# Dense FFN down projection: tensor-engine loop order for the second output half, with the last group's residual adds and the pooling layer's row norms interleaved on the vector engine

A Trainium2 kernel in raw Bass, reviewed for correctness before it was run.

## The reference

~~~python
import jax, jax.numpy as jnp
from jax import lax
import numpy as np
D_MODEL = 1024
BATCH = 1
SEQ = 512
DEPTH = 2
N_MIXERS = 2
N_HEADS = 8
QK_NOPE_DIM = 128
QK_ROPE_DIM = 64
V_HEAD_DIM = 128
Q_LORA_RANK = 512
KV_LORA_RANK = 256
ROPE_THETA = 10000.0
Q_BLOCK = 128
POOL_WINDOWS = (2, 4, 8, 16)
N_POOL_GROUPS = len(POOL_WINDOWS)
POOL_GROUP_DIM = D_MODEL // N_POOL_GROUPS
D_FF_DENSE = 2688
N_EXPERTS = 8
TOP_K = 2
D_FF_EXPERT = 1344
MOE_BLOCK = 256
RMS_EPS = 1e-6
N_MLA_LAYERS = (DEPTH + 1) // 2
N_POOL_LAYERS = DEPTH // 2
kernel_name = "hybrid_mla_pool_moe_decoder"
def rms_norm(x, g):
    xf = x.astype(jnp.float32)
    y = xf * lax.rsqrt(jnp.mean(xf * xf, axis=-1, keepdims=True) + RMS_EPS)
    return (y * g.astype(jnp.float32)).astype(x.dtype)
def rope_tables(positions):
    inv_freq = ROPE_THETA ** (-jnp.arange(0, QK_ROPE_DIM, 2, dtype=jnp.float32) / QK_ROPE_DIM)
    ang = positions.astype(jnp.float32)[..., None] * inv_freq
    return jnp.cos(ang), jnp.sin(ang)
def apply_rope(x, cos, sin):
    xf = x.astype(jnp.float32)
    x1, x2 = jnp.split(xf, 2, axis=-1)
    return jnp.concatenate([x1 * cos - x2 * sin, x2 * cos + x1 * sin], axis=-1).astype(x.dtype)
def mla(h, cos, sin, w_down, q_norm, w_uq, kv_norm, w_ukv, w_o):
    B, S, _ = h.shape
    down = h @ w_down
    c_q, c_kv, k_rope = jnp.split(down, [Q_LORA_RANK, Q_LORA_RANK + KV_LORA_RANK], axis=-1)
    q = (rms_norm(c_q, q_norm) @ w_uq).reshape(B, S, N_HEADS, QK_NOPE_DIM + QK_ROPE_DIM)
    q_nope, q_rope = q[..., :QK_NOPE_DIM], q[..., QK_NOPE_DIM:]
    q_rope = apply_rope(q_rope, cos[:, :, None, :], sin[:, :, None, :])
    k_rope = apply_rope(k_rope, cos, sin)
    kv = (rms_norm(c_kv, kv_norm) @ w_ukv).reshape(B, S, N_HEADS, QK_NOPE_DIM + V_HEAD_DIM)
    k_nope, v = kv[..., :QK_NOPE_DIM], kv[..., QK_NOPE_DIM:]
    scale = (QK_NOPE_DIM + QK_ROPE_DIM) ** -0.5
    q_nope = q_nope * scale
    q_rope = q_rope * scale
    outs = []
    for i in range(S // Q_BLOCK):
        q0, q1 = i * Q_BLOCK, (i + 1) * Q_BLOCK
        s = (jnp.einsum('bqhd,bkhd->bhqk', q_nope[:, q0:q1], k_nope[:, :q1])
             + jnp.einsum('bqhr,bkr->bhqk', q_rope[:, q0:q1], k_rope[:, :q1]))
        mask = jnp.arange(q0, q1)[:, None] >= jnp.arange(q1)[None, :]
        s = jnp.where(mask, s.astype(jnp.float32), -jnp.inf)
        p = jax.nn.softmax(s, axis=-1).astype(v.dtype)
        outs.append(jnp.einsum('bhqk,bkhd->bqhd', p, v[:, :q1]))
    o = jnp.concatenate(outs, axis=1).reshape(B, S, N_HEADS * V_HEAD_DIM)
    return o @ w_o
def multiscale_pool(h, pool_w, pool_scale):
    B, S, D = h.shape
    hf = h.astype(jnp.float32)
    t = jnp.arange(1, S + 1, dtype=jnp.float32)
    groups = []
    for g, w in enumerate(POOL_WINDOWS):
        hg = hf[..., g * POOL_GROUP_DIM:(g + 1) * POOL_GROUP_DIM]
        cs = jnp.cumsum(hg, axis=1)
        cs_lag = jnp.pad(cs[:, :S - w], ((0, 0), (w, 0), (0, 0)))
        cnt = jnp.minimum(t, float(w))[None, :, None]
        groups.append((cs - cs_lag) / cnt - hg)
    z = jnp.stack(groups, axis=2).astype(h.dtype)
    y = jnp.einsum('bsgc,gcd->bsgd', z, pool_w).reshape(B, S, D)
    return y * pool_scale
def swiglu(h, w_gate, w_up, w_down):
    return (jax.nn.silu(h @ w_gate) * (h @ w_up)) @ w_down
def moe_swiglu(h, router, w_gate, w_up, w_down):
    B, S, D = h.shape
    N = B * S
    NK = N * TOP_K
    xf = h.reshape(N, D)
    logits = (xf @ router).astype(jnp.float32)
    top_v, top_i = lax.top_k(logits, TOP_K)
    gates = jax.nn.softmax(top_v, axis=-1)
    flat_e = top_i.reshape(-1).astype(jnp.int32)
    flat_tok = jnp.arange(NK, dtype=jnp.int32) // TOP_K
    flat_g = gates.reshape(-1)
    order = jnp.argsort(flat_e)
    sorted_e = flat_e[order]
    counts = jnp.bincount(flat_e, length=N_EXPERTS).astype(jnp.int32)
    padded = (counts + MOE_BLOCK - 1) // MOE_BLOCK * MOE_BLOCK
    pad_end = jnp.cumsum(padded)
    pad_start = pad_end - padded
    start = jnp.cumsum(counts) - counts
    rank = jnp.arange(NK, dtype=jnp.int32) - start[sorted_e]
    dest = pad_start[sorted_e] + rank
    n_blocks = -(-NK // MOE_BLOCK) + N_EXPERTS
    P = n_blocks * MOE_BLOCK
    buf_tok = jnp.zeros((P,), jnp.int32).at[dest].set(flat_tok[order])
    buf_gate = jnp.zeros((P,), jnp.float32).at[dest].set(flat_g[order])
    block_e = jnp.clip(jnp.searchsorted(pad_end, jnp.arange(n_blocks, dtype=jnp.int32) * MOE_BLOCK,
                                        side='right'), 0, N_EXPERTS - 1).astype(jnp.int32)
    xb = xf[buf_tok].reshape(n_blocks, MOE_BLOCK, D)
    def expert_block(args):
        xblk, e = args
        return swiglu(xblk, w_gate[e], w_up[e], w_down[e])
    yb = lax.map(expert_block, (xb, block_e)).reshape(P, D)
    y = jnp.zeros((N, D), h.dtype).at[buf_tok].add(yb * buf_gate[:, None].astype(yb.dtype))
    return y.reshape(B, S, D)
def setup_inputs(seed: int = 0) -> dict:
    key = jax.random.key(seed)
    ks = iter(jax.random.split(key, 32))
    def w(shape, fan_in):
        return jax.random.normal(next(ks), shape, jnp.float32) * (fan_in ** -0.5)
    def gain(shape):
        return 1.0 + 0.05 * jax.random.normal(next(ks), shape, jnp.float32)
    LA, LB = N_MLA_LAYERS, N_POOL_LAYERS
    x = jax.random.normal(next(ks), (BATCH, SEQ, D_MODEL), jnp.float32)
    positions = (jnp.arange(SEQ, dtype=jnp.int32)[None, :]
                 + jax.random.randint(next(ks), (BATCH, 1), 0, 1024, dtype=jnp.int32))
    return {
        "x": x,
        "positions": positions,
        "attn_norm": gain((DEPTH, D_MODEL)),
        "ffn_norm": gain((DEPTH, D_MODEL)),
        "mla_w_down": w((LA, D_MODEL, Q_LORA_RANK + KV_LORA_RANK + QK_ROPE_DIM), D_MODEL),
        "mla_q_norm": gain((LA, Q_LORA_RANK)),
        "mla_w_uq": w((LA, Q_LORA_RANK, N_HEADS * (QK_NOPE_DIM + QK_ROPE_DIM)), Q_LORA_RANK),
        "mla_kv_norm": gain((LA, KV_LORA_RANK)),
        "mla_w_ukv": w((LA, KV_LORA_RANK, N_HEADS * (QK_NOPE_DIM + V_HEAD_DIM)), KV_LORA_RANK),
        "mla_w_o": w((LA, N_HEADS * V_HEAD_DIM, D_MODEL), N_HEADS * V_HEAD_DIM),
        "pool_w": w((LB, N_POOL_GROUPS, POOL_GROUP_DIM, POOL_GROUP_DIM), POOL_GROUP_DIM),
        "pool_scale": gain((LB, D_MODEL)),
        "ffn_w_gate": w((LA, D_MODEL, D_FF_DENSE), D_MODEL),
        "ffn_w_up": w((LA, D_MODEL, D_FF_DENSE), D_MODEL),
        "ffn_w_down": w((LA, D_FF_DENSE, D_MODEL), D_FF_DENSE),
        "moe_router": w((LB, D_MODEL, N_EXPERTS), D_MODEL),
        "moe_w_gate": w((LB, N_EXPERTS, D_MODEL, D_FF_EXPERT), D_MODEL),
        "moe_w_up": w((LB, N_EXPERTS, D_MODEL, D_FF_EXPERT), D_MODEL),
        "moe_w_down": w((LB, N_EXPERTS, D_FF_EXPERT, D_MODEL), D_FF_EXPERT),
        "final_norm": gain((D_MODEL,)),
    }
def reference(x, positions, attn_norm, ffn_norm, mla_w_down, mla_q_norm, mla_w_uq, mla_kv_norm,
              mla_w_ukv, mla_w_o, pool_w, pool_scale, ffn_w_gate, ffn_w_up, ffn_w_down,
              moe_router, moe_w_gate, moe_w_up, moe_w_down, final_norm):
    h = x
    cos, sin = rope_tables(positions)
    for layer in range(DEPTH):
        a = layer // 2
        hn = rms_norm(h, attn_norm[layer])
        if layer % N_MIXERS == 0:
            h = h + mla(hn, cos, sin, mla_w_down[a], mla_q_norm[a], mla_w_uq[a], mla_kv_norm[a],
                        mla_w_ukv[a], mla_w_o[a])
        else:
            h = h + multiscale_pool(hn, pool_w[a], pool_scale[a])
        hn = rms_norm(h, ffn_norm[layer])
        if layer % 2 == 0:
            h = h + swiglu(hn, ffn_w_gate[a], ffn_w_up[a], ffn_w_down[a])
        else:
            h = h + moe_swiglu(hn, moe_router[a], moe_w_gate[a], moe_w_up[a], moe_w_down[a])
    return rms_norm(h, final_norm)
_drawn_inputs = setup_inputs
def setup_inputs(seed=0):
    import zlib
    import numpy as np
    out = dict(_drawn_inputs(seed))
    spreads = {}
    factors = {'mla_q_norm': 2.741}
    for name, (base, spread) in spreads.items():
        noise = np.random.default_rng([zlib.crc32(name.encode()), seed]).standard_normal(out[name].shape)
        drawn = base * np.exp(spread * noise) if base else spread * noise
        out[name] = __import__('jax').numpy.asarray(drawn.astype(out[name].dtype))
    for name, factor in factors.items():
        out[name] = (out[name] * factor).astype(out[name].dtype)
    return out
~~~

## The kernel before

This version passed the check below.

Parts that the change does not touch are left out, as marked.

~~~python
from contextlib import ExitStack
import concourse.bass as bass
import numpy as np
from concourse import mybir
F32 = mybir.dt.float32
F32R = mybir.dt.float32r
BF16 = mybir.dt.bfloat16
I32 = mybir.dt.int32
ACT = mybir.ActivationFunctionType
ALU = mybir.AluOpType
AX = mybir.AxisListType
P = 128
D = 1024
S = 512
T = S // P
KD = D // P
H = 8
NOPE = 128
ROPE = 64
VD = 128
QR = 512
KVR = 256
DOWN = QR + KVR + ROPE
FF = 2688
FT = FF // P
FG = 3
FI = FT // FG
E = 8
FE = 1344
FEF = FE // P
FTAIL = FE - FEF * P
WINDOWS = (2, 4, 8, 16)
WMAX = max(WINDOWS)
GD = D // len(WINDOWS)
EPS = 1e-6
SCALE = (NOPE + ROPE) ** -0.5
NEG = -1e30
THETA = 10000.0
C = 144
CH = C // 2
NARROW = 128
JMAX = E + 2 * S // (C + 1) + 1
NJ = JMAX + 1
XZERO = -(-(JMAX + 2) * C // (FI * FG))
XROWS = FI * FG * XZERO
YPIECES = 2 * (FI - 2)
YZERO = -(-(JMAX - E) * C // YPIECES)
ZP = CH
MACTS = FEF + 1
AHEAD = 8
JUNITS = 3 * FEF + 2
NCOL = (512, 512, FE - 1024)
NU = 18
RAWS = 9
HIS = 6
GU_END = (4, 8, 14)
GU_AT = (0, 4, 10)
DN_AT = (8, 14, 16)
ROUND = 1.5 * 2.0 ** 23
TWO_PI = (6.28125, 0.00193500518798828125, 2 * np.pi - 6.28125 - 0.00193500518798828125)
PI_IN = 3.1415925
UNIT = 1024
SLOTS = 8
STAGES = 8
STAGES_OWN = 6
# ... lines 66 to 113 left out
def trunk(nc, a, out):
    plan = plan_weights()
    with ExitStack() as ctx:
        base = {}
        def sb(name, shape, dt=F32):
            t = ctx.enter_context(nc.sbuf_tensor(name, shape, dt))
# ... lines 120 to 123 left out
        def sem(name):
            return ctx.enter_context(nc.semaphore(name))
        bank = [ctx.enter_context(nc.psum_tensor(f"bank{b}", [P, 512], F32)) for b in range(8)]
# ... lines 127 to 186 left out
        f_hi, f_lo = (m[:, 0:FG * S].rearrange("p (k s) -> p k s", k=FG) for m in (act_hi_mem, act_lo_mem))
        def view(at, n, k=None):
            v = scratch[:, at:at + n]
            return v if k is None else v.rearrange("p (k n) -> p k n", k=k)
# ... lines 191 to 241 left out
        xbuf = nc.dram_tensor("xbuf", (XROWS, D), F32, kind="Internal").ap()
        ybuf = nc.dram_tensor("ybuf", (JMAX * C, D), F32, kind="Internal").ap()
# ... lines 244 to 373 left out
        def _(sp):
# ... lines 375 to 429 left out
            before_last = sp.value_load(table[0:1, NJ + 3:NJ + 4], min_val=1, max_val=JMAX - 1)
            def expert_job(job, final=False):
                e = sp.value_load(table[0:1, bass.ds(job + 1, 1)], min_val=0, max_val=E - 1)
                if not final:
# ... lines 434 to 493 left out
        def _(pool):
# ... lines 495 to 519 left out
            pool.dma_start(router[:, :, :], a["moe_router"][0].rearrange("(k p) e -> p k e", p=P),
                           allow_slow_non_contiguous=True).then_inc(router_landed, 16)
            g.iota(iota_e[:, :], [[1, E]], base=0, channel_multiplier=0, allow_small_or_imprecise_dtypes=True
                   ).then_inc(iotas_ready, 1)
# ... lines 524 to 531 left out
            for n, w in enumerate(WINDOWS):
                g.tensor_scalar(band0[:, n, :], band0[:, n, :], float(w), None, ALU.min).then_inc(counts_ready, 1)
            pool.wait_ge(counts_inv, 1)
            for n, w in enumerate(WINDOWS):
# ... lines 536 to 558 left out
            for i in range(FI):
                for j in range(FG):
                    if j == 0:
                        pool.wait_ge(prod_ready, i * FG + 2)
                    elif j == 2 and i < FI - 1:
                        pool.wait_ge(h_ffn, i * 8 + 4)
                    at = (i * FG + j) * XZERO
                    pool.dma_start(xbuf[at:at + XZERO, :], zero_rows[0:XZERO, :]).then_inc(zero_stored, 16)
# ... lines 567 to 575 left out
            pool.wait_ge(placed, 1)
            pool.wait_ge(zero_stored, 16 * (FI * FG + YPIECES + E - 2))
            for c in range(2 * T):
                pool.indirect_dma_start(out=xbuf, out_offset=bass.IndirectOffsetOnAxis(ap=dest[:, c:c + 1], axis=0),
                                        in_=xn[:, c % T, :], in_offset=None).then_inc(scattered, 16)
            pool.wait_ge(scattered, 16 * 2 * T)
            pool.sem_inc(yn_free, 1)
# ... lines 583 to 622 left out
        def _(act):
# ... lines 624 to 629 left out
            def split(name, j, i=0, job=0, n=UNIT, parts=P):
                st, sl = plan.stage(name, j), plan.slot(name, j, i)
                act.wait_ge(landed[st], plan.landed(name, j, i, job))
                s.copy(w_hi[0:parts, sl, 0:n], stage(st)[0:parts, 0:n]).then_inc(weight_hi, 1)
            def norm_std(q, t):
                link(s.activation(xn[:, t, :], h[:, t, :], ACT.Square, scale=D ** -0.5, accum_out=sumsq[:, q:q + 1]))
# ... lines 636 to 642 left out
            act.dma_start(posi[:, :], a["positions"].rearrange("o (t p) -> p (o t)", p=P),
                          allow_slow_non_contiguous=True).then_inc(pos_landed, 16)
            act.dma_start(freq, a["rope_freq"].partition_broadcast(P).rearrange("p o d -> p (o d)")
                          ).then_inc(freq_landed, 16)
# ... lines 647 to 662 left out
            def c_hi(t):
# ... lines 664 to 666 left out
                s.copy(kr_hi[:, tok], bank[3][:, 2 * P:3 * P])
                s.copy(ckvT_hi[:, :, tok], bank[3][:, 0:2 * P].rearrange("p (k n) -> p k n", k=2)).then_inc(cT_hi, 1)
            x_std(0)
            for k in range(2):
# ... lines 671 to 774 left out
            for t in range(T):
                if t == T - 1:
                    ffn_split(0)
                    norm_hi(T + 2, 2)
                    ffn_split(1)
                act.wait_ge(h_attn, t + 1)
                norm_std(T + t, t)
                if 0 < t < T - 1:
# ... lines 783 to 786 left out
            def ffn_act(i, j):
                act.wait_ge(gu_done, i * FG + j + 1)
                s.activation(f_silu[:, j % 2, :], bank[2 * (j % 2)][:, :], ACT.Silu).then_inc(silu_ready, 1)
                act.wait_ge(prod_ready, i * FG + j + 1)
                s.copy(f_hi[:, j, :], f_act[:, j % 2, :]).then_inc(act_hi, 1)
            def ffn(i, following):
                ffn_act(i, 0)
                for j in range(4, 9):
# ... lines 795 to 805 left out
            ffn(FI - 1, last_splits)
            act.wait_ge(zero_stored, 16 * (FI * FG + YPIECES + E - 2))
            for t in range(T):
                act.wait_ge(h_ffn, 8 * (FI - 1) + 4 + t + 1)
                norm_std(2 * T + t, t)
            for d in range(KD):
# ... lines 812 to 828 left out
            def unit_hi(u, n):
# ... lines 830 to 832 left out
                s.copy(u_hi[u % HIS][0:rows, 0:size], u_raw[u % RAWS][0:rows, 0:size]).then_inc(n_hi, 1)
            def expert_job(job, final=False):
                used = job * JUNITS + AHEAD
                def silu(par, count):
# ... lines 837 to 863 left out
                for b in range(2):
                    last = s.copy(yn[:, 0, b * 512:b * 512 + 512], bank[4 + b][0:CH, :])
                last.then_inc(n_y_left if final else y_ready, 1)
            with act.Fori(0, before_last) as job:
                expert_job(job)
            expert_job(before_last, final=True)
            unit_hi(3, 0)
            unit_hi(4, 0)
            act.dma_start(gain, gains["final"].partition_broadcast(P).rearrange("p o d -> p (o d)")).then_inc(final_landed, 16)
            narrow = act.value_load(table[0:1, NJ + 2:NJ + 3], min_val=1, max_val=JMAX)
            def narrow_job(n):
# ... lines 875 to 926 left out
        def _(pe):
            t_ = nc.tensor
            def mm3(dst, st_hi, st_lo, mv_hi, mv_lo, start, stop, check=False):
                t_.matmul(dst, st_lo, mv_hi, start=start, stop=False, skip_group_check=check)
                t_.matmul(dst, st_hi, mv_lo, start=False, stop=False, skip_group_check=check)
# ... lines 932 to 939 left out
            def norm_T(q, t, banks=(0, 1)):
# ... lines 941 to 944 left out
                transposes(xn[:, t, :], banks).then_inc(xnT_done, 1)
            def tok(t):
                return slice(t * P, (t + 1) * P)
            def down(t, between=None):
                pe.wait_ge(xnT_lo, t + 1)
                if t >= 2:
                    pe.wait_ge(c_ready, t - 1)
                b = 4 + 2 * (t % 2)
                def part(k, half):
                    lo, hi = ((0, QR), (QR, DOWN))[half]
                    sl = weights("down", k)
# ... lines 956 to 1001 left out
            def wkv(part, pair, k):
                m = (w_hi, w_lo)[part][:, plan.slot("pair", 1, pair), :].rearrange("p (k h n) -> p k h n", k=2, h=2)
                return m[:, k]
            def q_head(pair, hd, first=False):
                if not first:
                    pe.wait_ge(q2_ready, 2 * pair + hd)
# ... lines 1008 to 1010 left out
                last.then_inc(q_done, 1)
            def k_head(pair, hd, first=False):
                if not first:
                    pe.wait_ge(k_lo, 2 * pair + hd)
# ... lines 1015 to 1019 left out
            def values(pair, blocks):
                if pair and blocks[0] == 0:
                    pe.wait_ge(v_ready, 2 * pair)
                weights("pair", 1, pair)
                for t in blocks:
                    for k in range(2):
                        last = mm3(bank[6 + t // 2][:, t % 2 * 256:t % 2 * 256 + 256].rearrange("p (h n) -> p h n", h=2),
                                   ckvT_hi[:, k, tok(t)], ckvT_lo[:, k, tok(t)], wkv(0, pair, k)[:, :, NOPE:], wkv(1, pair, k)[:, :, NOPE:],
                                   k == 0, k == 1)
                if blocks[-1] == T - 1:
                    last.then_inc(v_done, 1)
            down(3, lambda: rope_q(0))
            latents_T(2)
            rope_q(1)
# ... lines 1034 to 1037 left out
            pe.wait_ge(rope_turned, 3)
            q_head(0, 0, True)
            k_head(0, 0, True)
            values(0, (3,))
            pe.wait_ge(rope_ready, T)
# ... lines 1043 to 1046 left out
            def attention(pair, filler):
                def scores(hd):
                    pe.wait_ge(k_lo, pair * 2 + hd + 1)
                    pe.wait_ge(q2_ready, pair * 2 + hd + 1)
                    for qb in range(T):
                        if qb == T - 1:
                            pe.wait_ge(o_lo, pair * 2 + hd + 1)
                        dst, n = bank[qb], (qb + 1) * P
                        mm3(dst[:, 0:n], qn_hi[:, hd, tok(qb)], qn_lo[:, hd, tok(qb)], kn_hi[:, hd, 0:n], kn_lo[:, hd, 0:n],
                            True, False)
                        for kr in (kr_lo, kr_hi):
                            t_.matmul(dst[:, 0:n], q2[:, hd, tok(qb)], kr[:, 0:n], start=False, stop=False)
                        t_.matmul(dst[:, tok(qb)], ident_b[:, :], causal[:, :], start=False, stop=True
                                  ).then_inc(scores_done, 1)
                def turn(hd):
# ... lines 1062 to 1083 left out
            def next_pair(pair):
                def filler(place):
                    if place == 0:
                        values(pair + 1, (0, 1))
                        q_head(pair + 1, 0)
                    elif place == 1:
                        k_head(pair + 1, 0)
                        q2_T(pair + 1, 0)
                    elif place == 2:
                        values(pair + 1, (2, 3))
                        q_head(pair + 1, 1)
# ... lines 1095 to 1100 left out
            def wo_part(t, k):
                sl = weights("wo", k)
                for half in range(2):
                    at = slice(512 * half, 512 * half + 512)
                    last = mm3(bank[4 + 2 * (t % 2) + half][:, :], oT_hi[:, k, tok(t)], oT_lo[:, k, tok(t)],
                               w_hi[:, sl, at], w_lo[:, sl, at], k == 0, k == H - 1)
                if t == T - 1:
                    last.then_inc(wo_freed, 1)
                elif k == H - 1:
                    last.then_inc(wo_done, 1)
            def first_heads(place):
# ... lines 1112 to 1118 left out
            for k in (H - 2, H - 1):
                pe.wait_ge(o_lo, 1 + k + 1)
                for t in range(2):
                    wo_part(t, k)
            pe.wait_ge(h_attn, 1)
            for k in range(H):
                wo_part(2, k)
            norm_T(T, 0)
            pe.wait_ge(h_attn, 2)
            for k in range(H):
                if k in (2, 6):
                    norm_T(T + 1 + k // 4, 1 + k // 4)
                wo_part(3, k)
            def gate_or_up(i, j, q):
                sl = weights("ffn", 2 * j + q, i)
                for k in range(KD):
                    last = mm3(bank[2 * (j % 2) + q][:, :], w_hi[:, sl, k * P:(k + 1) * P], w_lo[:, sl, k * P:(k + 1) * P],
                               hnT_hi[:, k, :], hnT_lo[:, k, :], k == 0, k == KD - 1)
                return last
            def first_tile():
                for lo, hi in ((0, S - P), (S - P, S)):
                    if lo:
                        pe.wait_ge(xnT_lo, 2 * T)
                    for q in range(2):
                        sl = weights("ffn", q)
                        if lo == 0:
                            if q == 0:
                                pe.wait_ge(xnT_lo, 2 * T - 1)
                            else:
                                norm_T(2 * T - 1, T - 1, banks=(2, 3))
                        for k in range(KD):
                            last = mm3(bank[q][:, lo:hi], w_hi[:, sl, k * P:(k + 1) * P], w_lo[:, sl, k * P:(k + 1) * P],
                                       hnT_hi[:, k, lo:hi], hnT_lo[:, k, lo:hi], k == 0 and lo == 0, k == KD - 1 and hi == S,
                                       check=True)
                return last
            def ffn(i, first=False):
                for j in range(FG):
                    if j == 2:
                        pe.wait_ge(prod_ready, i * FG + 1)
                    if first and j == 0:
                        last = first_tile()
                    else:
                        for q in range(2):
                            last = gate_or_up(i, j, q)
                    last.then_inc(gu_done, 1)
                sl = [weights("ffn", 2 * FG + j, i) for j in range(FG)]
                pe.wait_ge(act_lo, i * FG + 2)
                for half in range(2):
                    at = slice(512 * half, 512 * half + 512)
                    for j in range(FG):
                        if j == 2 and half == 0:
                            pe.wait_ge(act_lo, i * FG + 3)
                        for t in range(T):
                            if j == 0 and half:
                                pe.wait_ge(h_ffn, i * 8 + t + 1)
                            elif j == 0 and first:
                                pe.wait_ge(h_attn, T)
                            last = mm3(bank[4 + t][:, :], f_hi[:, j, tok(t)], f_lo[:, j, tok(t)],
                                       w_hi[:, sl[j], at], w_lo[:, sl[j], at], j == 0, j == FG - 1)
                            if j == FG - 1:
                                last.then_inc(ffn_done, 1)
            ffn(0, first=True)
            with pe.Fori(0, FI - 1) as i:
                ffn(i + 1)
            pe.wait_ge(consts_ready, 4)
            for t, d in [(t, d) for t in range(2) for d in range(KD)] + [(t, d) for d in range(KD) for t in range(2, T)]:
                if d == 0:
                    pe.wait_ge(xn_ready, 2 * T + t + 1)
                n = P + WMAX if t < T - 1 else P
                bands = (band_first if t == 0 else band)[:, d // 2, 0:n]
                last = t_.matmul(bank[d][:, t * P:t * P + n], xn[:, t, d * P:(d + 1) * P], bands,
                                 start=t == 0, stop=t == T - 1, skip_group_check=True)
                if t == T - 1:
                    last.then_inc(z_done, 1)
            mix_bank = (0, 2, 4, 0)
            def mix(t, groups):
                for g in groups:
                    sl = weights("pool", g // 2)
                    for k in range(2):
                        at = ((g % 2) * 2 + k) * GD
                        last = mm3(bank[mix_bank[t] + g // 2][:, g % 2 * GD:g % 2 * GD + GD],
                                   zT_hi[:, 2 * g + k, tok(t)], zT_lo[:, 2 * g + k, tok(t)],
                                   w_hi[:, sl, at:at + GD], w_lo[:, sl, at:at + GD], k == 0, k == 1)
                if groups[-1] == 3:
                    last.then_inc(mix_done, 1)
            def rows_T(t):
                pe.wait_ge(xn_ready, 3 * T + t + 1)
                pe.wait_ge(xnT_hi, 2 * T + t)
                pe.wait_ge(xnT_lo, 2 * T + t)
                transposes(xn[:, t, :], (6, 7)).then_inc(xnT_done, 1)
            def logits(t):
                pe.wait_ge(xnT_hi, 2 * T + t + 1)
                pe.wait_ge(xnT_lo, 2 * T + t + 1)
                for k in range(KD):
                    last = t_.matmul(bank[2][0:E, tok(t)], router[:, k, :], xnT[t % 2][:, k, :], start=k == 0, stop=k == KD - 1)
                if t == T - 1:
                    last.then_inc(logitsT_done, 1)
            pe.wait_ge(router_landed, 16)
            pe.wait_ge(z_lo, 4)
            mix(0, (0, 1))
            mix(1, (0, 1))
            pe.wait_ge(z_lo, KD)
            mix(0, (2, 3))
            mix(1, (2, 3))
            mix(2, (0, 1, 2, 3))
            rows_T(0)
# ... lines 1225 to 1232 left out
            for t in range(T):
                last = t_.transpose(bank[2][:, t * E:(t + 1) * E], logitsT[:, tok(t)], ident[0:E, 0:E])
            last.then_inc(logits_done, 1)
            pe.wait_ge(chosen, 1)
# ... lines 1237 to 1269 left out
            def gate_up(name, j, par, i=0, job=0, n=C):
                for q in range(2):
                    columns(bank[2 * par + q], landed_unit(name, j + q, i, job), n)
            def down_tile(name, j, par, prod, i, job, n, first=False, final=False):
                pe.wait_ge(prod_ready, prod)
                w = landed_unit(name, j, i, job)
                parts = FTAIL if final else P
                for k in range(KD):
                    col = k % 3 * C
                    last = t_.matmul(bank[4 + k // 3][:, col:col + n], w[0:parts, k * P:(k + 1) * P], e_act[0:parts, par, 0:n],
                                     start=first and k % 3 == 0, stop=final, skip_group_check=True)
                last.then_inc(expert_used, 1)
            pe.sem_inc(expert_used, AHEAD)
# ... lines 1283 to 1289 left out
            before_last = pe.value_load(table[0:1, NJ + 3:NJ + 4], min_val=1, max_val=JMAX - 1)
            def expert_job(job, final=False):
                acts = job * MACTS + FT
                turns = (FEF - 2) // 2 - 1
# ... lines 1294 to 1297 left out
                pe.wait_ge(y_ready_dve, job + 1)
                down_tile("step", 0, 0, acts + 1, 0, job, n, first=True)
                gate_up("step", 1, 0, 0, job, n)
                with pe.Fori(0, turns) as i:
                    down_tile("step", 3, 1, acts + i * 2 + 2, i, job, n)
                    gate_up("step", 4, 1, i, job, n)
                    down_tile("step", 0, 0, acts + i * 2 + 3, i + 1, job, n)
                    gate_up("step", 1, 0, i + 1, job, n)
                down_tile("step", 3, 1, acts + (2 * turns + 2), turns, job, n)
                gate_up("step", 4, 1, turns, job, n)
                down_tile("tail", 0, 0, acts + FEF - 1, 0, job, n)
                columns(bank[0], landed_unit("tail", 1, 0, job), n)
                pe.wait_ge(prod_ready, acts + FEF)
                x_T(job + 2)
                down_tile("tail", 2, 1, acts + FEF, 0, job, n)
                down_tile("tail", 3, 0, acts + MACTS, 0, job, n, final=True)
                if not final:
                    pe.wait_ge(xT_ready, job + 2)
                    columns(bank[0], landed_unit("tail", 4, 0, job), n)
# ... lines 1317 to 1325 left out
                last.then_inc(y_nat_done, 1)
                if not final:
                    columns(bank[1], landed_unit("tail", 5, 0, job), n)
            with pe.Fori(0, before_last) as job:
# ... lines 1330 to 1399 left out
        def _(dve):
# ... lines 1401 to 1406 left out
            def split(name, j, i=0, job=0, n=UNIT, parts=P):
                st, sl = plan.stage(name, j), plan.slot(name, j, i)
                dve.wait_ge(weight_hi, plan.unit(name, j, i, job) + 1)
                v.tensor_tensor(w_lo[0:parts, sl, 0:n], stage(st)[0:parts, 0:n], w_hi[0:parts, sl, 0:n],
                                ALU.subtract).then_inc(weight_lo, 1)
            def norm_rows(q, t):
                dve.wait_ge(std_ready, q + 1)
                col = q if q < 4 * T else q - 4 * T
# ... lines 1415 to 1452 left out
            def latents_lo(t):
# ... lines 1454 to 1458 left out
                v.tensor_tensor(ckvT_lo[:, :, tok], bank[3][:, 0:2 * P].rearrange("p (k n) -> p k n", k=2),
                                ckvT_hi[:, :, tok], ALU.subtract).then_inc(cT_lo, 1)
            dve.wait_ge(pos_landed, 16)
            dve.wait_ge(freq_landed, 16)
# ... lines 1463 to 1545 left out
            def attention(pair, more, between):
                def softmax(hd):
                    def largest(qb):
                        col = 4 * hd + qb
                        dve.wait_ge(scores_done, pair * 8 + col + 1)
                        v.tensor_reduce(neg_max[:, col:col + 1], bank[qb][:, 0:(qb + 1) * P], AX.X, ALU.max, negate=True
                                        ).then_inc(max_ready, 1)
                    def divide(qb):
# ... lines 1554 to 1557 left out
                        dve.wait_ge(inv_ready, pair * 8 + col + 1)
                        v.tensor_scalar(probs[:, hd, at:at + n], probs[:, hd, at:at + n], row_inv[:, col:col + 1], None,
                                        ALU.mult).then_inc(probs_ready, 1)
                    largest(0)
# ... lines 1562 to 1594 left out
                if more:
                    v_out(1)
                between(3)
            def next_pair(pair):
                return lambda place: split("pair", place - 1, pair + 2) if 1 <= place <= 2 else None
            for pair in range(H // 2 - 2):
                attention(pair, True, next_pair(pair))
            attention(H // 2 - 2, True, lambda place: [split("wo", k) for k in ((0,), (1, 2), (3,), (4, 5))[place]])
            attention(H // 2 - 1, False, lambda place: [split("wo", k) for k in ((6,), (7,), (), ())[place]])
            def add_attention(t):
                dve.wait_ge(x_again[t], 16)
                if t < T - 1:
                    dve.wait_ge(wo_done, t + 1)
                else:
                    dve.wait_ge(wo_freed, H)
                for half in range(2):
                    at = slice(512 * half, 512 * half + 512)
                    last = v.tensor_tensor(h[:, t, at], bank[4 + 2 * (t % 2) + half][:, :], h[:, t, at], ALU.add)
                last.then_inc(h_attn, 1)
            for t in range(T):
                if t == T - 1:
                    split("ffn", 0)
                    norm_lo(T + 2, 2)
                    split("ffn", 1)
                add_attention(t)
                norm_rows(T + t, t)
                if 0 < t < T - 1:
                    norm_lo(T + t - 1, t - 1)
            norm_lo(2 * T - 1, T - 1, banks=(2, 3))
            split("ffn", 2)
            split("ffn", 3)
            def ffn_act(i, j):
                n = i * FG + j + 1
                dve.wait_ge(silu_ready, n)
                v.tensor_tensor(f_act[:, j % 2, :], f_silu[:, j % 2, :], bank[2 * (j % 2) + 1][:, :], ALU.mult
                                ).then_inc(prod_ready, 1)
                dve.wait_ge(act_hi, n)
                v.tensor_tensor(f_lo[:, j, :], f_act[:, j % 2, :], f_hi[:, j, :], ALU.subtract).then_inc(act_lo, 1)
            def pool_scale():
                dve.wait_ge(pscale_landed, 16)
                for j in range(2):
                    dve.wait_ge(landed[plan.stage("pool", j)], plan.landed("pool", j))
                    w = stage(plan.stage("pool", j)).rearrange("p (g k n) -> p g k n", g=2, k=2)
                    scale = pscale[:, 512 * j:512 * j + 512].rearrange("p (g n) -> p g n", g=2)
                    v.tensor_tensor(w, w, scale.unsqueeze(2).broadcast_to([P, 2, 2, GD]), ALU.mult).then_inc(pool_scaled, 1)
            def ffn(i, following, scaling=None):
                ffn_act(i, 0)
                for j in range(4, 9):
                    split("ffn", j, i)
                ffn_act(i, 1)
                ffn_act(i, 2)
                if scaling:
                    scaling()
                for half in range(2):
                    following(half)
                    at = slice(512 * half, 512 * half + 512)
                    for t in range(T):
                        dve.wait_ge(ffn_done, i * 8 + 4 * half + t + 1)
                        v.tensor_tensor(h[:, t, at], bank[4 + t][:, :], h[:, t, at], ALU.add).then_inc(h_ffn, 1)
            with dve.Fori(0, FI - 1) as i:
                ffn(i, lambda half: [split("ffn", 2 * half + j, i + 1) for j in range(2)])
            ffn(FI - 1, lambda half: split("pool", half), pool_scale)
            for t in range(T):
                norm_rows(2 * T + t, t)
            for d in range(KD):
                dve.wait_ge(z_hi, d + 1)
                v.tensor_tensor(zT_lo[:, d, :], bank[d][:, :], zT_hi[:, d, :], ALU.subtract).then_inc(z_lo, 1)
            def rows_T(t):
                dve.wait_ge(xnT_done, 2 * T + t + 1)
                v.tensor_copy(xnT[t % 2][:, 4:8, :], bank[7][:, :].rearrange("p (k n) -> p k n", k=4)).then_inc(xnT_lo, 1)
            def add_mix(t):
                dve.wait_ge(mix_done, t + 1)
                for half in range(2):
                    at = slice(512 * half, 512 * half + 512)
                    last = v.tensor_tensor(h[:, t, at], bank[(0, 2, 4, 0)[t] + half][:, :], h[:, t, at], ALU.add)
                last.then_inc(h_mix, 1)
            add_mix(0)
            add_mix(1)
            norm_rows(3 * T, 0)
            add_mix(2)
            norm_rows(3 * T + 1, 1)
            rows_T(0)
            norm_rows(3 * T + 2, 2)
            add_mix(3)
            rows_T(1)
            norm_rows(3 * T + 3, 3)
            rows_T(2)
            rows_T(3)
            dve.wait_ge(logitsT_done, 1)
            v.tensor_copy(logitsT, bank[2][0:E, :]).then_inc(logitsT_ready, 1)
            def tab(n, width=T * E):
                return route[:, n * 32:n * 32 + width]
            def by_expert(n):
                return tab(n).rearrange("p (t e) -> p t e", t=T)
            def per_token(x):
                return x.unsqueeze(2).broadcast_to([P, T, E])
            def per_expert(x):
                return x.unsqueeze(1).broadcast_to([P, T, E])
            logit, eq, first, second, spare = (by_expert(n) for n in range(5))
            best = [tab(5 + n, T) for n in range(4)]
            index, count, is_wide, start_of, by_start = (tab(9 + n, E) for n in range(5))
            runs, ends, starts, spare16 = (tab(14 + n, 2 * E) for n in range(4))
            place_f = tab(18, 2 * T)
            row = tab(19, NJ + 4)[0:1]
            job_exp, job_hi = row[:, 1:NJ + 1], tab(20, NJ)[0:1]
            ended = route[0:1, 21 * 32:21 * 32 + NJ * 2 * E].rearrange("p (j e) -> p j e", e=2 * E)
            dve.wait_ge(logits_done, 1)
            dve.wait_ge(iotas_ready, 3)
            v.tensor_scalar(index, iota_e[:, :], -float(E), None, ALU.add)
            link(v.tensor_copy(tab(0), bank[2][:, 0:T * E]))
            def pick(logits, top, at, onehot):
# ... lines 1706 to 1709 left out
                link(v.tensor_tensor(onehot, per_expert(index), per_token(at), ALU.is_equal))
            pick(logit, best[0], best[1], first)
            link(v.scalar_tensor_tensor(spare, first, -1e38, logit, ALU.mult, ALU.add))
            pick(spare, best[2], best[3], second)
            link(v.tensor_tensor(gate1[:, :], best[2], best[0], ALU.subtract))
            v.tensor_tensor(picked[:, :, :], first, second, ALU.add).then_inc(chosen, 1)
            dve.wait_ge(rank_done, 1)
            rank = bank[5][:, 0:T * E].rearrange("p (t e) -> p t e", t=T)
            slot0 = best[0]
            link(v.tensor_tensor(slot0, first[:, :, 0], second[:, :, 0], ALU.add))
            link(v.tensor_scalar(slot0, slot0, -2.0 * S, 2.0 * S, ALU.mult, ALU.add))
            link(v.tensor_tensor(slot0, slot0, rank[:, :, 0], ALU.add))
            for t in range(T):
                last = v.tensor_scalar(chosen_x[:, t, :], iota_c, slot0[:, t:t + 1], None, ALU.is_equal)
            last.then_inc(sel_ready, 1)
            dve.wait_ge(exp_gate, 1)
            link(v.tensor_scalar(gate0[:, :], gate1[:, :], 1.0, None, ALU.add))
            link(v.reciprocal(gate0[:, :], gate0[:, :]))
            link(v.tensor_tensor(gate1[:, :], gate1[:, :], gate0[:, :], ALU.mult))
            link(v.tensor_copy(count, bank[5][:, T * E:(T + 1) * E]))
            link(v.tensor_scalar(start_of, count, float(C), 1.0, ALU.is_gt, ALU.add))
            for more in range(2, -(-S // C)):
                link(v.scalar_tensor_tensor(start_of, count, float(more * C), start_of, ALU.is_gt, ALU.add))
            link(v.tensor_scalar(is_wide, count, float(NARROW), None, ALU.is_gt))
            link(v.scalar_tensor_tensor(is_wide, iota_e[:, :], 1.5, is_wide, ALU.is_lt, ALU.max))
            link(v.tensor_tensor(runs[:, 0:E], start_of, is_wide, ALU.mult))
# ... lines 1736 to 1743 left out
            link(v.tensor_tensor(start_of, start_of, starts[:, E:], ALU.add))
            link(v.tensor_scalar(by_start, start_of, float(C), None, ALU.mult))
            link(v.tensor_tensor(spare, rank, per_expert(by_start), ALU.add))
            for n, onehot in enumerate((first, second)):
                link(v.tensor_tensor(eq, onehot, spare, ALU.mult))
                link(v.tensor_reduce(place_f[:, n * T:(n + 1) * T], eq, AX.X, ALU.add))
# ... lines 1750 to 1754 left out
            link(v.tensor_tensor(job_exp, job_exp, job_hi, ALU.add))
            link(v.tensor_scalar(job_exp, job_exp, float(E - 1), None, ALU.min))
            link(v.scalar_tensor_tensor(row[:, 0:1], ends[0:1, E - 1:E], 1.0, ends[0:1, 2 * E - 1:], ALU.add, ALU.max))
            v.tensor_copy(row[:, NJ + 1:NJ + 2], ends[0:1, E - 1:E])
            v.tensor_tensor(row[:, NJ + 2:NJ + 3], row[:, 0:1], ends[0:1, E - 1:E], ALU.subtract)
            link(v.tensor_scalar(row[:, NJ + 3:NJ + 4], ends[0:1, E - 1:E], -1.0, None, ALU.add))
            v.tensor_copy(table[0:1, 0:NJ + 4], row).then_inc(routed, 1)
            def x_out(at):
# ... lines 1763 to 1770 left out
            def unit_lo(u, n):
                rows, size = n_size(u)
                dve.wait_ge(n_hi, n * NU + (u + 1))
                v.tensor_tensor(u_lo[u % RAWS][0:rows, 0:size], u_raw[u % RAWS][0:rows, 0:size], u_hi[u % HIS][0:rows, 0:size],
                                ALU.subtract).then_inc(n_lo, 1)
            def expert_job(job, final=False):
                def product(f, par):
                    dve.wait_ge(silu_ready, job * MACTS + f + (FT + 1))
# ... lines 1779 to 1784 left out
                v.tensor_tensor(e_act[0:FTAIL, 0, :], e_silu[0:FTAIL, 0, :], e_up[0:FTAIL, :], ALU.mult
                                ).then_inc(prod_ready, 1)
                if final:
                    dve.wait_ge(n_x_hi, 1)
                    for b, k0, k1 in ((1, 0, 3), (7, 3, 6), (3, 6, 8)):
# ... lines 1790 to 1799 left out
                for b in range(2):
                    last = v.tensor_copy(yn[:, 1, b * 512:b * 512 + 512], bank[6 + b][0:CH, :])
                last.then_inc(n_y_right if final else y_ready_dve, 1)
            with dve.Fori(0, before_last) as job:
                expert_job(job)
            dve.sem_inc(n_prod, 1)
            expert_job(before_last, final=True)
            unit_lo(2, 0)
            unit_lo(3, 0)
# ... lines 1809 to 1870 left out
_INS = ["x", "positions", "attn_norm", "ffn_norm", "mla_w_down", "mla_q_norm", "mla_w_uq", "mla_kv_norm", "mla_w_ukv",
        "mla_w_o", "pool_w", "pool_scale", "ffn_w_gate", "ffn_w_up", "ffn_w_down", "moe_router", "moe_w_gate", "moe_w_up",
        "moe_w_down", "final_norm"]
def kernel(**inputs):
# ... lines 1875 to 1879 left out
    args = {name: nc.dram_tensor(f"in_{name}", v.shape, mybir.dt.from_np(v.dtype), kind="ExternalInput").ap()
            for name, v in arrays.items()}
    out = nc.dram_tensor("out_0", (1, S, D), F32, kind="ExternalOutput").ap()
# ... lines 1883 to 1886 left out
~~~

## The change

The down projection of each FFN group runs its second 512-column half token tile by token tile instead of weight tile by weight tile. Each tile's result is then finished, and can be added to `h`, while the tensor engine works on the next tile. In the last group the vector engine uses this: after each second-half add it normalises the rows of the previous token tile, so the pooling layer's input is prepared under the remaining matmuls instead of after all four adds.

~~~diff
--- before.py
+++ after.py
@@ -1162,22 +1162,25 @@
                             last = gate_or_up(i, j, q)
                     last.then_inc(gu_done, 1)
                 sl = [weights("ffn", 2 * FG + j, i) for j in range(FG)]
                 pe.wait_ge(act_lo, i * FG + 2)
-                for half in range(2):
+                def down_tile(t, j, half):
                     at = slice(512 * half, 512 * half + 512)
+                    last = mm3(bank[4 + t][:, :], f_hi[:, j, tok(t)], f_lo[:, j, tok(t)],
+                               w_hi[:, sl[j], at], w_lo[:, sl[j], at], j == 0, j == FG - 1)
+                    if j == FG - 1:
+                        last.then_inc(ffn_done, 1)
+                if first:
+                    pe.wait_ge(h_attn, T)
+                for j in range(FG):
+                    if j == 2:
+                        pe.wait_ge(act_lo, i * FG + 3)
+                    for t in range(T):
+                        down_tile(t, j, 0)
+                for t in range(T):
+                    pe.wait_ge(h_ffn, i * 8 + t + 1)
                     for j in range(FG):
-                        if j == 2 and half == 0:
-                            pe.wait_ge(act_lo, i * FG + 3)
-                        for t in range(T):
-                            if j == 0 and half:
-                                pe.wait_ge(h_ffn, i * 8 + t + 1)
-                            elif j == 0 and first:
-                                pe.wait_ge(h_attn, T)
-                            last = mm3(bank[4 + t][:, :], f_hi[:, j, tok(t)], f_lo[:, j, tok(t)],
-                                       w_hi[:, sl[j], at], w_lo[:, sl[j], at], j == 0, j == FG - 1)
-                            if j == FG - 1:
-                                last.then_inc(ffn_done, 1)
+                        down_tile(t, j, 1)
             ffn(0, first=True)
             with pe.Fori(0, FI - 1) as i:
                 ffn(i + 1)
             pe.wait_ge(consts_ready, 4)
@@ -1636,9 +1639,9 @@
                     dve.wait_ge(landed[plan.stage("pool", j)], plan.landed("pool", j))
                     w = stage(plan.stage("pool", j)).rearrange("p (g k n) -> p g k n", g=2, k=2)
                     scale = pscale[:, 512 * j:512 * j + 512].rearrange("p (g n) -> p g n", g=2)
                     v.tensor_tensor(w, w, scale.unsqueeze(2).broadcast_to([P, 2, 2, GD]), ALU.mult).then_inc(pool_scaled, 1)
-            def ffn(i, following, scaling=None):
+            def ffn(i, following, scaling=None, final=False):
                 ffn_act(i, 0)
                 for j in range(4, 9):
                     split("ffn", j, i)
                 ffn_act(i, 1)
@@ -1650,13 +1653,14 @@
                     at = slice(512 * half, 512 * half + 512)
                     for t in range(T):
                         dve.wait_ge(ffn_done, i * 8 + 4 * half + t + 1)
                         v.tensor_tensor(h[:, t, at], bank[4 + t][:, :], h[:, t, at], ALU.add).then_inc(h_ffn, 1)
+                        if final and half and t:
+                            norm_rows(2 * T + t - 1, t - 1)
             with dve.Fori(0, FI - 1) as i:
                 ffn(i, lambda half: [split("ffn", 2 * half + j, i + 1) for j in range(2)])
-            ffn(FI - 1, lambda half: split("pool", half), pool_scale)
-            for t in range(T):
-                norm_rows(2 * T + t, t)
+            ffn(FI - 1, lambda half: split("pool", half), pool_scale, final=True)
+            norm_rows(3 * T - 1, T - 1)
             for d in range(KD):
                 dve.wait_ge(z_hi, d + 1)
                 v.tensor_tensor(zT_lo[:, d, :], bank[d][:, :], zT_hi[:, d, :], ALU.subtract).then_inc(z_lo, 1)
             def rows_T(t):
~~~

## The check

The check is the build for the chip, then a run in the instruction-level simulator with its race detector on. The run must end, and the outputs must be finite and agree with the reference within bounds. The ways it can end:

A. it passes
B. a data race: two accesses to the same memory (SBUF, PSUM or DRAM) that nothing orders, a PSUM bank conflict among them
C. a semaphore race: a wait that different increments can meet, or an increment or clear that is not ordered with a wait and can change what the wait sees
D. deadlock or hang: instructions wait on each other for ever, whether the build finds the cycle, the simulator stops, or the run times out
E. NaN or inf turns up in an output or on the way
F. wrong values: finite, but they differ from the reference by more than the check allows
G. a read of memory that was never written or still holds another tile's data, or an access out of bounds
H. the build refuses the kernel: no space, an operand or instruction that the hardware rules do not allow, or a check of the builder such as low-precision accumulation
I. the chip stops the program with an error

## The review, before the run

Constants: FT = 21, FG = 3, FI = 7, T = 4. Over the FFN, `ffn_done` and `h_ffn` each reach 56. The last group covers 49 to 56: half 0 gives 49–52 and half 1 gives 53–56.

**Counts.** The new PE loops increment `ffn_done` at j == 2 in the order t = 0..3 for half 0, then t = 0..3 for half 1. That is the old order, and it matches `ffn_done, i * 8 + 4 * half + t + 1`. Safe.

**Accumulation groups.** Each `bank[4 + t]` has one open group, with start at j == 0 and stop at j == 2. The t-outer order keeps this. Half 1 restarts a bank only after `pe.wait_ge(h_ffn, i * 8 + t + 1)`, which is the half-0 add of that bank. Safe.

**Trip to trip.** Half 0 of the next trip has no `h_ffn` wait. It is covered by `act_lo, i * FG + 2`, which DVE increments after the previous trip's adds. The hoisted `h_attn` wait is equivalent to the old one.

**Python scope.** The local `down_tile` does not disturb the later one of that name. `final`, `half` and `t` are Python values, and the call with `final=True` is outside the Fori.

**Cycle over the norms.** DVE now waits for `std_ready` 9 after its add t = 1 (`h_ffn` 54). ACT needs only `h_ffn` 53 for `norm_std(8, 0)`, and 54 for the next, so DVE's own progress suffices. ACT also waits for `zero_stored` first. The visible pool stores need only `prod_ready` 20 in the last trip and have no `h_ffn` wait there (`i < FI - 1`). The issuers of the other pieces are not shown; a wait there for `h_ffn` 55 or 56 would close a cycle, but nothing suggests one.

**h into the norm.** `norm_rows(2 * T + t - 1, t - 1)` reads rows whose add is ordered through `h_ffn`, ACT and `std_ready`. Safe.

**Banks 6 and 7 between the down projection and the pooling matmuls.** This place deserves the least trust. After the FFN, PE runs the band matmuls into `bank[d]` for d = 0..7. The order is t = 0 over all d, and the only data wait is `if d == 0: pe.wait_ge(xn_ready, 2 * T + t + 1)`.

For t = 0 that is `xn_ready` >= 9, the result of `norm_rows(8, 0)`. Before the change all four `norm_rows` followed all four half-1 adds. `xn_ready` 9 therefore also meant that DVE had finished reading banks 4 to 7. No other visible wait protects those banks.

After the change DVE runs add t=0, add t=1, norm 0 (`xn_ready` 9), add t=2 from bank 6, norm 1, add t=3 from bank 7, norm 2, then norm 3. When `xn_ready` reaches 9, banks 4 and 5 have been read but banks 6 and 7 may not have been. PE may then write `bank[6][:, 0:144]` and `bank[7][:, 0:144]` with `start=True`, while DVE still has `v.tensor_tensor(h[:, t, at], bank[4 + t][:, :], ...)` to do for t = 2 and 3. `consts_ready` 4 appears to concern constants only. `xn_ready` 10 comes only after d = 0..7 of t = 0, and it precedes the bank-7 add too.

PE issues these writes after its own down matmuls, so `ffn_done` orders the DVE read only after the earlier PE write. Nothing orders the read before the next write.

Timing may hide it. Half 1 costs PE about 9 × 0.216 µs per tile, so DVE may nearly keep up. Around six or seven short matmuls separate the start of the band stage from banks 6 and 7. That is luck rather than order, and a race detector should report it even if the numbers come out right. On the chip, the Trainium skill's page "PSUM — Partial Sum Buffer" says that a PE write meeting a VectorE access in the same bank and quadrant raises an error. If the write wins, the first 144 columns of that half of `h` receive pooling sums.

The repair is a wait for `h_ffn` 8 * FI (56) before d = 6, or waits for 55 before bank 6 and 56 before bank 7.

**Numerics, shapes, dtypes.** Unchanged. No new memory is read before it is written.

Chances: A 5%, B 84%, C 1%, D 5%, E 0.5%, F 3%, G 0.5%, H 0.5%, I 0.5%.

Forecast: B.

## The result

The version failed with a data race.

~~~text
PsumBankConflict: PSUM bank conflict (core 0): PE WRITE(bank6) and the earlier DVE READ(bank6) both use PSUM bank 6, partitions 0-31, and nothing orders them: the earlier instruction is DVE instruction #458 and engine PE is only synchronized with DVE instructions through #457. Two engines may not access one 2048-byte PSUM bank within the same 32-partition quadrant at the same time, reads included and whether or not their bytes overlap (here partitions 0-127 on DVE and 0-127 on PE): the bank is one single-ported RAM per partition and the hardware does not arbitrate. On trn2 the NEFF runs to completion and NRT reports TRAINIUM_NC_ERROR_TYPE_PSUM_COLLISION (NRT_EXEC_COMPLETED_WITH_ERR, code 1004), a colliding read can return corrupted data and a colliding Activation or DVE write is mostly dropped; measured for every pairing of a PE write, an Activation read or write and a DVE read or write in one block, clean across quadrants and across banks. Order the two with a semaphore wait, or put them on different banks. (neuron-cc's scheduler fences such pairs, in a pass concourse does not run; Tile serializes the accesses to each PSUM bank.)
Prior Instruction I-5964 : DVE TensorTensor wait:S[ffn_done]>=55 out=[dt.float32@h_set+2560:[[4096, 128], [1, 512]]] in=[dt.float32@bank6_set:[[512, 128], [1, 512]], dt.float32@h_set+2560:[[4096, 128], [1, 512]]] op=AluOpType.add  update:S[h_ffn]++1
Current Instruction I-3956 :  PE Matmult out=[dt.float32@bank6_set:[[512, 128], [1, 144]]] in=[dt.float32@scratch_set+7600:[[9216, 128], [1, 144]], dt.float32@scratch_set+768:[[9216, 128], [1, 128]]] start_tensor_calc=True stop_tensor_calc=False tile_size=(128, 128) tile_position=(0, 0) 
~~~

## The repair

A later version passed the same check. Against the failing version:

~~~diff
--- before.py
+++ after.py
@@ -1178,21 +1178,24 @@
                         down_tile(t, j, 0)
                 for t in range(T):
                     pe.wait_ge(h_ffn, i * 8 + t + 1)
                     for j in range(FG):
                         down_tile(t, j, 1)
             ffn(0, first=True)
             with pe.Fori(0, FI - 1) as i:
                 ffn(i + 1)
             pe.wait_ge(consts_ready, 4)
-            for t, d in [(t, d) for t in range(2) for d in range(KD)] + [(t, d) for d in range(KD) for t in range(2, T)]:
+            for t, d in [(t, d) for half in range(2) for t in range(2) for d in range(4 * half, 4 * half + 4)] + [
+                    (t, d) for d in range(KD) for t in range(2, T)]:
                 if d == 0:
                     pe.wait_ge(xn_ready, 2 * T + t + 1)
+                if t == 0 and d >= 4:
+                    pe.wait_ge(h_ffn, 8 * (FI - 1) + 4 + (d - 4) + 1)
                 n = P + WMAX if t < T - 1 else P
                 bands = (band_first if t == 0 else band)[:, d // 2, 0:n]
                 last = t_.matmul(bank[d][:, t * P:t * P + n], xn[:, t, d * P:(d + 1) * P], bands,
                                  start=t == 0, stop=t == T - 1, skip_group_check=True)
                 if t == T - 1:
                     last.then_inc(z_done, 1)
             mix_bank = (0, 2, 4, 0)
             def mix(t, groups):
                 for g in groups:
~~~

## Why

The fault is a read of PSUM that lost its only protection when the vector engine's work was reordered. No line of the pooling matmul loop on PE changed. What changed is the meaning of the semaphore on which that stage waits.

The last FFN group has `FI - 1` = 6. Its second-half adds on DVE wait for `ffn_done` at 6 * 8 + 4 + t + 1, which is 53 to 56 for t = 0..3. They read `bank[4 + t]`, so banks 4 to 7. The tool's earlier instruction waits for `S[ffn_done]>=55`, reads bank 6 and writes `h_set+2560`. That is t = 2, because `h[:, 2, 512:]` starts at element 2 * 1024 + 512 = 2560.

The tool's later instruction is a PE matmul into bank 6, 144 columns wide, with `start_tensor_calc=True` and an operand at `scratch_set+768`. That is t = 0, d = 6 of the band loop: `n = P + WMAX` is 144, `start=t == 0` is true, and `d * P` is 768.

Before the change, all four `norm_rows(2 * T + t, t)` came after all four second-half adds on DVE. `xn_ready` at 9 therefore implied that banks 4 to 7 had been read. PE waits for exactly this in `if d == 0: pe.wait_ge(xn_ready, 2 * T + t + 1)`, and then writes banks 0 to 7 in turn without another data wait.

The change put `norm_rows(2 * T + t - 1, t - 1)` inside the add loop under `if final and half and t:`. DVE's order became add 0, add 1, norm 0, add 2, norm 1, add 3, norm 2, norm 3. `xn_ready` 9 now comes after the reads of banks 4 and 5 only. PE's latest `h_ffn` wait is `i * 8 + t + 1` with t = 3, which is 52 and covers none of this group's second-half adds. Nothing orders the add of t = 2 before the matmul into bank 6.

The tool says that PE is synchronized with DVE through #457 and names #458. This fits #457 being the end of norm 0 and #458 being the next add. Most of the body of `norm_rows` is not printed, so the identity of #457 is inferred.

Bank 7 has the same gap: `xn_ready` 9, and 10 as well, is raised before the add of t = 3. The report printed names bank 6 alone.

In the repair, the curing lines are `if t == 0 and d >= 4:` and `pe.wait_ge(h_ffn, 8 * (FI - 1) + 4 + (d - 4) + 1)`. For d = 4..7 they wait for 53, 54, 55 and 56, the increments attached to the adds that read banks 4..7. This is a real order from each read to the write, not a silencing of the check. The waits for 53 and 54 add nothing if DVE raises `xn_ready`, since norm 0 already follows those adds. In the new loop order the wait for 55 adds nothing either, since PE has by then waited for `xn_ready` 10, which follows the add of t = 2; the wait for 56 does the work.

The new loop order, four d values for t = 0 and then t = 1 in each half, is not needed for the cure. It keeps t = 0 before t = 1 in every bank and gives PE eight matmuls in banks 0 to 3 before the first new wait. The waits without that reordering were not run. The reshaped down-projection loops on PE were kept unchanged in the passing version.

The report rests on missing order. It does not settle whether the two accesses overlapped in time, nor whether the values would have come out right. It lists the DVE read as the earlier one.

## On a chip

Yes, if the two accesses meet in time: the Trainium skill's page "PSUM — Partial Sum Buffer" says that the hardware does not arbitrate a PE write against a VectorE read in one bank and quadrant, raises a collision error (status 1004) and can return wrong data to the read. If the reported PE write simply came first, the code shows that pooling sums would be added into `h` for 144 columns. Whether the timing on a chip would bring either about is not shown.

## The review in hindsight

The review was right, in place and in letter. The deciding step was to ask what `xn_ready` 9 had implied before: "`xn_ready` 9 therefore also meant that DVE had finished reading banks 4 to 7." It then listed DVE's new order and found that "banks 4 and 5 have been read but banks 6 and 7 may not have been." The reported pair is the first of the two that it named.

It also separated the two directions of order: `ffn_done` puts the DVE read after the earlier PE write but says nothing about the next write. Its proposed waits for `h_ffn` 55 and 56 are the two that matter in the repair.

The suspicion of a cycle through `zero_stored` was left open on issuers that are not printed. The passing version keeps the interleaved norms, so no such cycle exists there.

## What to carry to other kernels

When work that raises a semaphore moves earlier on its engine, list everything that the semaphore used to imply by program order, not only the data it is named for. Each buffer or PSUM bank that a waiter overwrites needs an order from each of its earlier readers to the overwrite. Where readers of several banks are interleaved with the signalling work, check bank by bank which reads come before each increment. An order from a write to its reader gives no order from that reader to the next write.
